# A change to a kernel

A Trainium2 kernel in raw Bass. Each change is traced through the code before it is run; then its result is given, and at the end why.

## The inputs

From the reference program:

~~~python
D_MODEL = 2048
BATCH = 1
SEQ = 1024
DEPTH = 1
DEC_BATCH = 8
DEC_SEQ = 16
PAST_LEN = 512
CHUNK = 64
QBLOCK = 128
D_ATTN = D_MODEL // 2
D_CONV = D_MODEL - D_ATTN
N_HEADS = 8
HEAD_DIM = D_ATTN // N_HEADS
N_KV_HEADS = 2
KV_GROUP = N_HEADS // N_KV_HEADS
KV_DIM = N_KV_HEADS * HEAD_DIM
N_IDX_HEADS = 16
IDX_DIM = 64
TOPK_MAX = 256
CONV_WIDTH = 3
RMS_EPS = 1e-6
SPLIT_SIZES = (D_ATTN, KV_DIM, KV_DIM, D_ATTN, N_IDX_HEADS * IDX_DIM, IDX_DIM, N_IDX_HEADS,
               D_CONV, D_CONV, D_CONV, D_CONV)
D_PROJ = 3 * D_ATTN + 2 * KV_DIM + N_IDX_HEADS * IDX_DIM + IDX_DIM + N_IDX_HEADS + D_CONV * 3
kernel_name = "hybrid_dsa_shortconv_stream_step"
_drawn_inputs = setup_inputs
def setup_inputs(seed: int = 0) -> dict:
    key = jax.random.key(seed)
    ks = jax.random.split(key, 12)
    f32 = jnp.float32
    return {
        "x_prompt": jax.random.normal(ks[0], (BATCH, SEQ, D_MODEL), f32),
        "x_sample": jax.random.normal(ks[1], (DEC_BATCH, DEC_SEQ, D_MODEL), f32),
        "cache_k": jax.random.normal(ks[2], (DEPTH, DEC_BATCH, PAST_LEN, N_KV_HEADS, HEAD_DIM), f32),
        "cache_v": jax.random.normal(ks[3], (DEPTH, DEC_BATCH, PAST_LEN, N_KV_HEADS, HEAD_DIM), f32),
        "cache_idx_k": jax.random.normal(ks[4], (DEPTH, DEC_BATCH, PAST_LEN, IDX_DIM), f32),
        "state_conv": jax.random.normal(ks[5], (DEPTH, DEC_BATCH, CONV_WIDTH - 1, D_CONV), f32),
        "g_pre": 1.0 + 0.05 * jax.random.normal(ks[6], (DEPTH, D_MODEL), f32),
        "w_in": jax.random.normal(ks[7], (DEPTH, D_MODEL, D_PROJ), f32) * D_MODEL ** -0.5,
        "w_conv": jax.random.normal(ks[8], (DEPTH, CONV_WIDTH, D_CONV), f32) * CONV_WIDTH ** -0.5,
        "w_out": jax.random.normal(ks[9], (DEPTH, D_MODEL, D_MODEL), f32) * D_MODEL ** -0.5,
        "g_post": 1.0 + 0.05 * jax.random.normal(ks[10], (DEPTH, D_MODEL), f32),
    }
def setup_inputs(seed=0):
    import zlib
    import numpy as np
    out = dict(_drawn_inputs(seed))
    spreads = {}
    factors = {}
    for name, (base, spread) in spreads.items():
        noise = np.random.default_rng([zlib.crc32(name.encode()), seed]).standard_normal(out[name].shape)
        drawn = base * np.exp(spread * noise) if base else spread * noise
        out[name] = __import__('jax').numpy.asarray(drawn.astype(out[name].dtype))
    for name, factor in factors.items():
        out[name] = (out[name] * factor).astype(out[name].dtype)
    return out
~~~

## The kernel

This version passes the check below. Parts that the changes do not touch are left out, as marked.

~~~python
from contextlib import ExitStack
import concourse.bass as bass
from concourse import mybir
F32 = mybir.dt.float32
F32R = mybir.dt.float32r
BF16 = mybir.dt.bfloat16
ALU = mybir.AluOpType
ACT = mybir.ActivationFunctionType
AX_X = mybir.AxisListType.X
P = 128
D = 2048
KT = D // P
SEQ, NB, NS = 1024, 8, 16
PAST = 512
T_A, T_B = 512 + NB * NS, 512
# ... lines 16 to 18 left out
TT = {"A": T_A // P, "B": T_B // P}
HD, IH, ID = 128, 16, 64
TOPK = 256
KEYS_S = PAST + NS
HALF_S = KEYS_S // 2
TOPK_S = min(TOPK, KEYS_S // 4)
PAD_S = -TOPK_S % 8
ROUNDS, ROUNDS_S = TOPK // 8, (TOPK_S + PAD_S) // 8
# ... lines 27 to 34 left out
_FIRST = ([("kiwi", 0, KI0)] + [("k", i, K0 + P * i) for i in range(2)] + [("v", i, V0 + P * i) for i in range(2)]
          + [("qi", i, QI0 + P * i) for i in range(8)] + [("q", i, Q0 + P * i) for i in range(8)])
_CONV = [t for c in range(8) for t in (("cg", c, CG0 + P * c), ("hc", c, HC0 + P * c),
# ... lines 38 to 44 stand in the diff
NT = len(TILES)
OUT_A, OUT_B = 2 * NP, 2 * NP + NO
PHASE_START = (0, NP, OUT_A, OUT_B)
PHASE_LAST = (NP - 1, OUT_A - 1, OUT_B - 1, NT - 1)
# ... lines 49 to 57 stand in the diff
EV_SPILLS = {}
TURN = {}
_c = [0, 0]
for _i, _t in enumerate(TILES):
    if _t[1] in BUFFERED:
        EV[_i] = len(EV)
        _c[EV[_i] % 2] += _t[1] in SPILLED
        EV_SPILLS[_i] = tuple(_c)
    if _t[1] in TURNED:
        TURN[_i] = len(TURN)
EV_TILE = {v: k for k, v in EV.items()}
def turned_before(n, group=None, kinds=TURNED):
# ... lines 70 to 75 stand in the diff
    return "A" if b < 4 else "B"
def pieces(b):
    n = P * (b + 1)
# ... lines 79 to 97 stand in the diff
    blocks = range(4) if group == "A" else range(4, 8)
    units = [(b, kv) for kv in range(2) for b in blocks]
    for i, (b, kv) in enumerate(units):
        if i == 0:
            out += [(("KK", group, 0), 2), (("QQ", *units[0]), 2)]
# ... lines 103 to 131 stand in the diff
    place([(("CHUNKS", 0), 1), (("CHUNKS", 1), 1), (("IK", "A"), 2)]
          + index_steps(2, US_A) + index_steps(3, US_A) + stream_index_steps(), 22, NP - 7)
    place([(("NX", i), 8) for i in range(5, 9)], NP - 6, NP - 1)
    softmax_b = softmax_steps("B", US_A)
    first = softmax_b[:3]
# ... lines 137 to 146 stand in the diff
TAIL = SLOTS * NT
SIDE = timetable()
ORDER = [s for slot in sorted(SIDE) for s in SIDE[slot]]
# ... lines 150 to 159 left out
    kind, n = step[0], NTH[step]
    same = [s for s in ORDER if s[0] == kind]
    before_it = ORDER[:POSITION[step]]
    if kind in ("KS", "QI") and n > 0:
# ... lines 164 to 173 left out
    if kind in ("IKS", "FIN") and n > 1:
# ... lines 175 to 183 left out
    kind = step[0]
# ... lines 185 to 188 left out
    group = step[1] if kind in ("IK", "KK", "VV") else group_of(step[1]) if kind in ("QI", "QQ") else "A"
# ... lines 190 to 201 left out
UNITS = sum(1 for s in ORDER if s[0] == "ZZ")
# ... lines 203 to 209 left out
def build(nc, x_prompt, x_sample, cache_k, cache_v, cache_idx_k, state_conv, g_pre, w_in, w_conv, w_out, g_post,
# ... lines 211 to 216 left out
    z_og = scratch("z_og", T_A, D)
    spill_to = {"q": z_q, "k": z_k, "kiwi": z_kiwi, "qi": z_qi, "ga": z_ga, "gb": z_mix[1024:D]}
    w_in_v = w_in[0].rearrange("(k p) e -> p k e", p=P)
    w_out_v = w_out[0].rearrange("(k p) e -> p k e", p=P)
# ... lines 221 to 227 left out
    with ExitStack() as ctx:
        def semaphores(names):
# ... lines 230 to 246 stand in the diff
            "z_dve")
        (sem_z_out, sem_qqs_ld, sem_ks_tr, sem_ks_cp, sem_ss_pe, sem_ss_max, sem_ss_nb, sem_ss_exp, sem_ss_norm,
         sem_ps_tr, sem_ps_cp, sem_pvs_pe, sem_vs_dve, sem_zs_out) = semaphores(
            "z_out qqs_ld ks_tr ks_cp ss_pe ss_max ss_nb ss_exp ss_norm ps_tr ps_cp pvs_pe vs_dve zs_out")
        (sem_o_ms, sem_o_rt, sem_o_rs, sem_fin, sem_fin_out, sem_dve_chain, sem_pool_chain) = semaphores(
            "o_ms o_rt o_rs fin fin_out dve_chain pool_chain")
        sem_w_ld = semaphore_ring("w_ld", RING)
        sem_evac = semaphore_ring("evac", 2)
        sem_ev_rdy = semaphore_ring("ev_rdy", 2)
        sem_ev_out = semaphore_ring("ev_out", 2)
        sem_nat_out = semaphore_ring("nat_out", 2)
# ... lines 258 to 265 left out
        def sb(name, shape, dt=F32, stack=ctx):
            return stack.enter_context(nc.sbuf_tensor(name, shape, dt))
        act_hi = sb("act_hi", [P, KT, T_A], F32R)
        act_lo = sb("act_lo", [P, KT, T_A], F32R)
        w_raw = sb("w_raw", [P, RING, KT // 2, P])
# ... lines 271 to 276 stand in the diff
        c_us = conv[:, 2440:2440 + NB * 18].rearrange("p (b t) -> p b t", b=NB)
        def z_place(g, k):
            ring, t = (4, 5)[g], (T_A, T_B)[g]
# ... lines 280 to 287 stand in the diff
        ident = sb("ident", [P, P])
        sel = sb("sel", [P, 112 + P])
        wcv = sb("wcv", [P, 3, 8])
        st = sb("st", [P, 8, 2 * NB])
# ... lines 292 to 298 stand in the diff
        x_stat = [[stat[:, 44 + 6 * u + i:45 + 6 * u + i] for i in range(4)] for u in range(2)]
        x_sums = [stat[:, 48 + 6 * u:50 + 6 * u] for u in range(2)]
        o_stat = [stat[:, 24 + 5 * i:29 + 5 * i] for i in range(4)]
        attention = ExitStack()
        F = sb("F", [P, 4096], F32, attention)
# ... lines 304 to 322 left out
        ikt, r_s = F[0:ID, 2560:2560 + KEYS_S], F[:, 3088:3088 + KEYS_S]
# ... lines 324 to 333 left out
        o_nat = sb("o_nat", [P, 4, D])
        fin_o = sb("fin_o", [P, 2, D])
# ... lines 336 to 341 stand in the diff
                return ps[:, a:a + 2, 0:T_A // 2], lambda t: t[:, 0:T_A].rearrange("p (a n) -> p a n", a=2)
            return ps[:, a, 0:T_B], lambda t: t[:, 0:T_B]
# ... lines 344 to 352 left out
        def _(sp):
            def spilled(group, kind, index):
                done = EV_SPILLS[tile_number(group, kind, index)]
                sp.wait_ge(sem_ev_out[0], 16 * done[0])
                sp.wait_ge(sem_ev_out[1], 16 * done[1])
            def load_weights(h):
# ... lines 359 to 373 stand in the diff
                    sp.wait_ge(sem_ik_lo, 1)
                    sp.wait_ge(sem_qi_lo, QI_A)
                rows = token_rows(x_prompt[0], xs, i)
                for c in range(2):
                    sp.dma_start(buf[c], rows[:, 1024 * c:1024 * (c + 1)]).then_inc(sem_x_ld[2 * slot + c], 16)
# ... lines 379 to 391 left out
            def spill(n):
                group, kind, index, _ = TILES[n]
                e, t, c = EV[n], TOKENS[group], COLUMN[group]
                sp.wait_ge(sem_ev_rdy[e % 2], e // 2 + 1)
                sp.dma_start(spill_to[kind][P * index:P * (index + 1), c:c + t], ev[:, e % 2, 0:t]
# ... lines 397 to 409 stand in the diff
                                   "v": (new_v_p[0, 0][:, index], new_v_s[0][:, :, index], P)}[kind]
                sp.dma_start(dst_p[rows].rearrange("(i p) d -> p i d", p=P), nat[:, 0:4, 0:w]
# ... lines 412 to 417 stand in the diff
                kind, n = step[0], NTH[step]
                if kind == "IK":
# ... lines 420 to 469 left out
                    sp.wait_ge(sem_ik_lo, 1 if group == "A" else 2)
# ... lines 471 to 531 left out
            def stores(step):
# ... lines 533 to 549 left out
                elif kind == "FIN":
                    i = step[1]
                    src = fin_o[:, i % 2] if i < 5 else o_nat[:, i - 5]
                    for c in range(2):
                        cut = slice(D // 2 * c, D // 2 * (c + 1))
                        sp.wait_ge(sem_fin, 2 * n + c + 1)
                        sp.dma_start(token_rows(y_prompt[0], ys, i)[:, cut], src[:, cut]).then_inc(sem_fin_out, 16)
            def load_final(i):
                sp.wait_ge(sem_z_out, 16 * UNITS)
                sp.wait_ge(sem_z_lo, 2 * KT)
# ... lines 560 to 566 stand in the diff
            sp.dma_start(gbc[:], g_pre[0:1, :].broadcast_to([P, D])).then_inc(sem_g_ld, 16)
# ... lines 568 to 580 left out
            for slot in range(TAIL + 1):
# ... lines 582 to 599 left out
                if n and s == 2 and TILES[n - 1][1] in SPILLED:
# ... lines 601 to 606 stand in the diff
                if slot == SLOTS * (OUT_A + 2):
                    sp.wait_ge(sem_hc_rdy, 16)
                    for c in range(8):
                        part = slice(P * c, P * c + P)
# ... lines 611 to 617 left out
            for step in SIDE[TAIL]:
# ... lines 619 to 624 stand in the diff
            sp.wait_ge(sem_z_out, 16 * UNITS)
            sp.wait_ge(sem_zs_out, 16)
            spilled("B", "ga", 7)
        @block.gpsimd
        def _(pool):
# ... lines 630 to 659 left out
        def _(pe):
# ... lines 661 to 680 left out
            def gemm(n, s):
                group = TILES[n][0]
                count = 2 if group == "A" else 1
                w = TOKENS[group] // count
                bank = 2 * (n % 2)
                if s == 0:
                    pe.wait_ge(sem_evac[n % 2], n // 2)
                steps, views = range(PER * s, PER * (s + 1)), range(count)
                if n == 0:
                    steps, views = range(2 * PER * (s % 4), 2 * PER * (s % 4 + 1)), (s // 4,)
                if s % 4 == 0 or n == 0:
                    pe.wait_ge(sem_w_lo, 2 * n + steps[0] // 8 + 1)
                if n == 0:
                    pe.wait_ge(sem_x_lo, 12 if s < 4 else NX_A)
# ... lines 695 to 702 stand in the diff
                            for x in views:
                                last = nc.tensor.matmul(ps[:, bank + x, 0:w], wt[:, r, k % 8], a[:, k, w * x:w * (x + 1)],
                                                        start=(k == 0 and wt is w_hi and a is act_hi),
# ... lines 706 to 713 stand in the diff
                for i in range(TT[TILES[n][0]]):
                    last = transpose(ps[:, a + i // 4, P * (i % 4):P * (i % 4) + P], ev[:, e % 2, P * i:P * i + P])
# ... lines 716 to 721 stand in the diff
                                                start=(i == 0), stop=(i == len(operands) - 1))
                return last
            def index_step(step):
                kind, n = step[0], NTH[step]
                if kind == "HEAD":
                    _, b, hp = step
                    pe.wait_ge(sem_ik_lo, NTH["IK", group_of(b)] + 1)
                    pe.wait_ge(sem_qi_lo, NTH["QI", b, hp // 4] + 1)
# ... lines 730 to 746 left out
                elif kind == "HS":
                    _, b, j = step
                    pe.wait_ge(sem_iks_cp, b + 1)
                    pe.wait_ge(sem_qs_ld, 16 * 25)
                    pe.wait_ge(sem_hs_r, n)
                    for x in range(2):
                        lhs = qs_v[:, b, 8 * j:8 * j + 8].rearrange("p h q -> p (h q)")
                        last = nc.tensor.matmul(ps[:, 4 + x, 0:HALF_S], lhs, ikt[:, HALF_S * x:HALF_S * (x + 1)],
# ... lines 755 to 765 stand in the diff
                for i, (lhs, rhs) in enumerate(((v_hi, pt_hi), (v_hi, pt_lo), (v_lo, pt_hi))):
                    last = nc.tensor.matmul(ps[:, 4, :], lhs[:, P * j:P * j + P], rhs[:, p % 2],
                                            start=(j == 0 and i == 0), stop=(j == count - 1 and i == 2))
                last.then_inc(sem_pv_pe, 1)
            def softmax_step(step):
# ... lines 771 to 775 left out
                    pe.wait_ge(sem_kk_lo, NTH["KK", group_of(b), kv] + 1)
                    pe.wait_ge(sem_s_max, max(n - 1, 0))
                    pe.wait_ge(sem_z_dve, u)
                    pe.wait_ge(sem_pt_lo, before(step, "PT"))
# ... lines 780 to 827 left out
                elif kind == "VS":
# ... lines 829 to 832 left out
                    for kv in range(2):
                        for t in range(5):
                            r = P if t < 4 else NS
                            v = (vs[:, t] if t < 4 else vs_new)[:, P * kv:P * kv + P]
                            last = nc.tensor.matmul(ps[:, 6, 64 * kv:64 * kv + 64], v,
                                                    pts[0:r, t, 64 * kv:64 * kv + 64], start=(t == 0), stop=(t == 4))
                    last.then_inc(sem_pvs_pe, 1)
            pe.wait_ge(sem_const, 1)
            for m in range(12):
# ... lines 842 to 848 stand in the diff
                if n and s == 1 and TILES[n - 1][1] in TURNED:
                    turn(n - 1)
                if n == NP - 1 and s % 2:
                    for i in range(4):
                        norm_unit(NX_A + 2 * (s - 1) + i)
# ... lines 854 to 860 stand in the diff
                return nc.scalar.activation(out, in_, ACT.Copy)
            def split_high(h):
                if h < 2 * NT:
                    act.wait_ge(sem_w_ld[h % RING], 16 * (h // RING + 1))
                    act.wait_ge(sem_gemm, max(h - RING + 1, 0))
                    copy(w_hi[:, h % RING], w_raw[:, h % RING]).then_inc(sem_w_hi, 1)
# ... lines 867 to 879 left out
            def unit_high(m):
# ... lines 881 to 883 left out
                if m >= NX_A:
                    passed(0, 4 * j + 3)
                copy(act_hi[:, 4 * j:4 * j + 4, t:t + P], ps[:, 4 + m % 4].rearrange("p (r t) -> p r t", r=4)
# ... lines 887 to 893 stand in the diff
                else:
                    act.wait_ge(sem_passed, 6 * phase + s + 1 - (s > 3))
            def z_high(g, k):
                m, t = k + KT * g, TOKENS["AB"[g]]
                passed(1 + g, k)
                place, loaded, count = z_place(g, k)
                act.wait_ge(loaded, count)
                copy(act_hi[:, k, 0:t], place).then_inc(sem_z_hi, 1)
            def evacuate(n):
# ... lines 903 to 906 left out
                if kind in BUFFERED and kind != "gb":
# ... lines 908 to 914 left out
                    if kind not in TURNED:
                        act.wait_ge(sem_ev_rdy[e % 2], e // 2 + 1)
                        act.sem_inc(sem_evac[n % 2], 1)
                elif kind == "cg":
                    act.wait_ge(sem_hc_rdy, c)
                    copy(like(c_cg), src).then_inc(sem_cg_rdy, 1)
                    act.wait_ge(sem_cg_rdy, c + 1)
                    act.sem_inc(sem_evac[n % 2], 1)
                elif kind == "gb":
                    act.wait_ge(sem_gb_used, c)
# ... lines 925 to 941 stand in the diff
                    w = 512 if step[1] == "A" else 1024
                    act.wait_ge(sem_ik_ld, 32 if step[1] == "A" else 96)
# ... lines 944 to 946 left out
                elif kind == "QI":
                    act.wait_ge(sem_qi_ld, 32 * (n + 1))
                    act.wait_ge(sem_head_pe, 2 * before(step, "HEAD"))
# ... lines 950 to 952 left out
                elif kind == "HEAD":
                    for odd in range(2):
                        act.wait_ge(sem_head_pe, 2 * n + 1 + odd)
                        v, _ = score_view(4 + 2 * odd, step[1])
                        nc.scalar.activation(v, v, ACT.Relu, scale=(ID * IH * 1.0) ** -0.5).then_inc(sem_relu, 1)
                elif kind == "IKS":
                    b = step[1]
                    act.wait_ge(sem_iks_tr, b + 1)
                    act.wait_ge(sem_hs_pe, 2 * b)
                    if b == 0:
# ... lines 963 to 968 stand in the diff
                    w = 512 if step[1] == "A" else 1024
# ... lines 970 to 976 left out
                    act.wait_ge(sem_pv_pe, before(step, "PT"))
# ... lines 978 to 1040 left out
            for slot in range(TAIL + SLOTS):
                n, s = divmod(slot, SLOTS)
                if n and s == 0:
# ... lines 1044 to 1051 stand in the diff
                if slot < TAIL:
                    for step in SIDE.get(slot, ()):
                        index_step(step)
                        softmax_step(step)
                        root_step(step)
# ... lines 1057 to 1066 stand in the diff
            chain = [0]
            def link(ins):
# ... lines 1069 to 1103 left out
            def z_low(g, k):
                m, t = k + KT * g, TOKENS["AB"[g]]
                dve.wait_ge(sem_z_hi, m + 1)
                low(act_lo[:, k, 0:t], z_place(g, k)[0], act_hi[:, k, 0:t]).then_inc(sem_z_lo, 1)
# ... lines 1108 to 1151 left out
            def conv_gate(n):
                group, _, c, _ = TILES[n]
                t, e = TOKENS[group], EV[n]
                dve.wait_ge(sem_gb_silu, c + 8 * (group == "B") + 1)
                out, turned = ev_free(e)
                dve.wait_ge(sem_ev_out[e % 2], out)
                dve.wait_ge(sem_nat_pe, turned)
# ... lines 1159 to 1161 left out
                dve.sem_inc(sem_gb_used, 1)
            def turned_out(n):
                group, kind, index, _ = TILES[n]
# ... lines 1165 to 1185 stand in the diff
                if kind == "kiwi":
                    w0 = 0 if group == "A" else 5
# ... lines 1188 to 1193 stand in the diff
                    w = 512 if step[1] == "A" else 1024
                    dve.wait_ge(sem_ik_hi, n + 1)
                    low(keys_lo[:, 0:w], raw[:, 0:w], keys_hi[:, 0:w]).then_inc(sem_ik_lo, 1)
                elif kind == "QI":
                    dve.wait_ge(sem_qi_hi, n + 1)
                    cut = (slice(64, 128), slice(1024 * step[2], 1024 * step[2] + 1024))
                    low(qv[cut], qraw[64:128, :], qv[cut]).then_inc(sem_qi_lo, 1)
# ... lines 1201 to 1216 left out
                elif kind == "TK":
# ... lines 1218 to 1222 left out
                        dve.wait_ge(sem_isum, 2 * before(step, "HEAD"))
# ... lines 1224 to 1227 left out
                    if last_rounds(step):
# ... lines 1229 to 1231 left out
                        dve.sem_inc(sem_mask, 1)
                elif kind == "CHUNKS":
                    w = P * (step[1] + 1)
                    dve.wait_ge(sem_mask_out, 16 * MASKS.index(step[1]))
                    link(nc.vector.memset(msk[:, 0, 0:w], 0.0))
                    link(nc.vector.memset(msk[0:64, 0, w - 64:w], NEG_MASK))
# ... lines 1238 to 1249 stand in the diff
            def divide(b, h, n):
                dve.wait_ge(sem_s_exp, n + 1)
                link(nc.vector.reciprocal(rs[:, h:h + 1], sm[:, h:h + 1]))
                p = p_all[:, h, 0:P * (b + 1)]
                nc.vector.tensor_scalar(p, p, rs[:, h:h + 1], None, ALU.mult).then_inc(sem_s_norm, 1)
# ... lines 1255 to 1272 left out
                        dve.wait_ge(sem_pt_pe, before(step, "PT"))
                        dve.wait_ge(sem_x_read, 9)
                        dve.wait_ge(sem_pvs_pe, before(step, "VS"))
                    v, like = score_view(4 + 2 * (h % 2), b)
                    nc.vector.tensor_tensor_reduce(out=like(p_all[:, h]), in0=v, in1=like(msk[:, NTH["QQ", b, kv] % 2]),
                                                   scale=1.0, scalar=-3.0e38, op0=ALU.add, op1=ALU.max,
                                                   accum_out=mx[:, h:h + 1]).then_inc(sem_s_max, 1)
# ... lines 1280 to 1291 left out
                    dve.wait_ge(sem_pv_pe, before(step, "PT"))
# ... lines 1293 to 1314 left out
                                            ).then_inc(sem_vs_dve, 1)
            def final_step(step):
# ... lines 1317 to 1323 stand in the diff
                    dve.wait_ge(sem_o_rt, n + 1)
                    link(inverse_root(o_stat))
# ... lines 1326 to 1345 left out
            for slot in range(TAIL + SLOTS):
# ... lines 1347 to 1351 left out
                if n and s == 1 and TILES[n - 1][1] == "gb":
# ... lines 1353 to 1358 stand in the diff
                if slot < TAIL:
                    for step in SIDE.get(slot, ()):
                        index_step(step)
                        softmax_step(step)
                        final_step(step)
# ... lines 1364 to 1373 stand in the diff
def final_slot(i):
# ... lines 1375 to 1394 left out
~~~

## The check

Each version is built for the chip and then run in the instruction-level simulator with its race detector on. The run must end, and the outputs must be finite and agree with the reference within bounds. A version can fail by a data race, a semaphore race, a deadlock, NaN or inf, wrong values, a read of memory that it has not written, or a refusal by the build. The simulator fills memory that was never written with NaN and refuses most reads of bytes that still belong to an earlier tile.

## Change 1, to the kernel above

~~~diff
--- before.py
+++ after.py
@@ -38,7 +38,8 @@
                                        ("bg", c, BG0 + P * c), ("gb", c, GB0 + P * c))]
 _GATE = [("ga", i, GA0 + P * i) for i in range(8)]
 PROJ = {"A": _FIRST + _CONV + _GATE, "B": _FIRST + _GATE[:6] + _CONV + _GATE[6:]}
-OUTP = [("o", i, P * i) for i in range(KT)]
+OUTP = [("o", i, 2 * P * (i // 2)) for i in range(KT)]
+OW, PAIRS = 2 * P, KT // 2
 NP, NO = len(PROJ["A"]), len(OUTP)
 TILES = ([("A", *t) for t in PROJ["A"]] + [("B", *t) for t in PROJ["B"]]
          + [("A", *t) for t in OUTP] + [("B", *t) for t in OUTP])
@@ -49,9 +50,9 @@
 SLOTS = 8
 PER = KT // SLOTS
 RING = 3
-TURNED = ("kiwi", "k", "v", "o")
+TURNED = ("kiwi", "k", "v")
 SPILLED = ("kiwi", "k", "qi", "q", "ga", "gb")
-BUFFERED = SPILLED + ("v", "o")
+BUFFERED = SPILLED + ("v",)
 def tile_number(group, kind, index):
     return next(n for n, t in enumerate(TILES) if t[:3] == (group, kind, index))
 EV = {}
@@ -70,6 +71,14 @@
     return sum(1 for x in TURN if x < n and TILES[x][1] in kinds and group in (None, TILES[x][0]))
 def block_column(b):
     return P * b + (P if b >= 4 else 0)
+def z_pieces(slot):
+    n, s = divmod(slot, SLOTS)
+    if n == PHASE_LAST[1]:
+        return [(0, 2 * s), (0, 2 * s + 1)]
+    late = [(1, k) for k in (0, 1, 2, 3, 4, 5, 6, 7)]
+    if n == PHASE_LAST[2]:
+        return late[2 * s:2 * s + 2] if s < 4 else [(1, 8 + s - 4)]
+    return [(1, 12 + s)] if n == PHASE_LAST[2] + 1 and s < 4 else []
 def mask_half(b):
     return int(b != "s" and b >= 4)
 def group_of(b):
@@ -79,19 +88,19 @@
     k = 1 if n <= 512 else 2
     return k, n // k
 US_A, US_B = 1.63, 1.30
-IKW, PAUSE = 3, 0
-TKF, FA, FB, FS = 1.1, 1.0, 1.2, 1.0
+W = dict(top=1.1, head=1.15, first=2, keys=3, s=0.6, norm=1, pt=1.4, zz=1.5, hs=2.5, iks=2, sa=1.0, sb=1.2, streams=1.0,
+         ks=2, ss=2, ps=1.5, start=1.5, at=0, nx=0)
 def index_steps(b, us):
     n = P * (b + 1)
     out = [(("QI", b, 0), 1)]
     for hp in range(IH // 2):
-        out += [(("HEAD", b, hp), (2 * (n + 60) / 960 * 1.15 + 0.3) / us)] + ([(("QI", b, 1), 0)] if hp == 2 else [])
-    out[-1] = (out[-1][0], out[-1][1] + 2 / us)
-    return out + [(("TK", b, r), TKF * 2 * 2 * (n + 190) / 960 / us) for r in range(0, ROUNDS, 2)]
+        out += [(("HEAD", b, hp), (2 * (n + 60) / 960 * W["head"] + 0.3) / us)] + ([(("QI", b, 1), 0)] if hp == 2 else [])
+    out[-1] = (out[-1][0], out[-1][1] + W["first"] / us)
+    return out + [(("TK", b, r), W["top"] * 2 * 2 * (n + 190) / 960 / us) for r in range(0, ROUNDS, 2)]
 def stream_index_steps():
     out = [(("QS",), 2)]
     for b in range(NB):
-        out += [(("IKS", b), 2), (("HS", b, 0), 2), (("SEL", b, 0), 0), (("HS", b, 1), 2), (("SEL", b, 1), 0)]
+        out += [(("IKS", b), W["iks"]), (("HS", b, 0), 1.5), (("HS", b, 1), W["hs"]), (("SEL", b), 0)]
     return out + [(("ISCS",), 1)] + [(("TK", "s", r), 2) for r in range(0, ROUNDS_S, 2)]
 def softmax_steps(group, us):
     out = []
@@ -103,29 +112,27 @@
         if b == blocks[0]:
             out += [(("VV", group, kv), 1)]
         n = P * (b + 1)
-        out += [(("S", b, kv, h), ((n + 60) / 960 + n / 1920 + 0.6) / us) for h in range(4)]
-        out += [(("NRM", b, kv), (1 + n / 1000) / us), (("PT", b, kv, 0), 1.4 / us)]
+        out += [(("S", b, kv, h), ((n + 60) / 960 + n / 1920 + W["s"]) / us) for h in range(4)]
+        out += [(("NRM", b, kv), (W["norm"] + n / 1000) / us), (("PT", b, kv, 0), W["pt"] / us)]
         if i + 1 < len(units):
             if b == blocks[-1]:
                 out += [(("KK", group, 1), 0)]
             out += [(("QQ", *units[i + 1]), 0)]
-        out += [(("PT", b, kv, j), 1.4 / us) for j in range(1, b + 1)]
-        out += [(("ZZ", b, kv), 1.5 / us)]
+        out += [(("PT", b, kv, j), W["pt"] / us) for j in range(1, b + 1)]
+        out += [(("ZZ", b, kv), W["zz"] / us)]
     return out
 def stream_softmax_steps():
     out = [(("QQS",), 1), (("KS", 0), 3)]
     for b in range(NB):
-        out += [(("SS", b), 2)] + ([(("KS", b + 1), 2)] if b + 1 < NB else []) + [(("PS", b), 1.5), (("VS", b), 1)]
+        out += [(("SS", b), W["ss"])] + ([(("KS", b + 1), W["ks"])] if b + 1 < NB else []) + [(("PS", b), W["ps"]), (("VS", b), 1)]
     return out + [(("ZS",), 1)]
 PLACED = [0]
 def timetable():
     side = {}
-    def place(steps, tile, end, pause=0):
+    def place(steps, tile, end):
         at = float(SLOTS * tile)
         at = max(at, float(PLACED[0]))
         for step, width in steps:
-            if SLOTS * pause <= at < SLOTS * (pause + 1):
-                at = SLOTS * (pause + 1)
             side.setdefault(min(int(at), SLOTS * end - 1), []).append(step)
             at += width
         PLACED[0] = at
@@ -137,10 +144,10 @@
     softmax_b = softmax_b[3:]
     cut = [s[0] for s in softmax_b].index(("ZZ", 7, 0)) + 1
     early = [s for s in softmax_b[:cut] if s[0] not in (("KK", "B", 1), ("QQ", 4, 1))]
-    place([(s, FA * w) for s, w in softmax_steps("A", US_B)] + [(s, FS * w) for s, w in stream_softmax_steps()], NP + 1.5, NP + 22)
-    place([(("IK", "B"), IKW)] + [s for b in range(4, 7) for s in index_steps(b, US_B)]
-          + index_steps(7, US_B)[:12] + [(s, 0) for s, _ in first] + index_steps(7, US_B)[12:] + [(s, w * FB) for s, w in early], NP + 17, 2 * NP + 3, PAUSE)
-    place([(("KK", "B", 1), 2), (("QQ", 4, 1), 2)] + [(s, w * FB) for s, w in softmax_b[cut:]], 2 * NP + 1.7, OUT_B - 1)
+    place([(s, W["sa"] * w) for s, w in softmax_steps("A", US_B)] + [(s, W["streams"] * w) for s, w in stream_softmax_steps()], NP + W["start"], NP + 22)
+    place([(("IK", "B"), W["keys"])] + [s for b in range(4, 7) for s in index_steps(b, US_B)]
+          + index_steps(7, US_B)[:12] + [(s, 0) for s, _ in first] + index_steps(7, US_B)[12:] + [(s, w * W["sb"]) for s, w in early], NP + 17, 2 * NP + 3)
+    place([(("KK", "B", 1), 2), (("QQ", 4, 1), 2)] + [(s, w * W["sb"]) for s, w in softmax_b[cut:]], 2 * NP + 1.7, OUT_B - 1)
     place([(("RMS", "A"), 3)] + [(("FIN", i), 16) for i in range(5)], OUT_B + 1, OUT_B + 14)
     side[TAIL] = [("RMS", "B")] + [("FIN", i) for i in range(5, 9)]
     return side
@@ -230,17 +237,17 @@
             return tuple(ctx.enter_context(nc.semaphore(name)) for name in names.split())
         def semaphore_ring(name, k):
             return [ctx.enter_context(nc.semaphore(f"{name}{i}")) for i in range(k)]
-        (sem_w_hi, sem_w_lo, sem_gemm, sem_passed, sem_nat_pe, sem_nat_cp, sem_nat_sq, sem_cg_rdy, sem_hc_rdy,
+        (sem_w_hi, sem_w_lo, sem_gemm, sem_passed, sem_nat_pe, sem_nat_cp, sem_nat_sq, sem_o_cp, sem_og_out, sem_cg_rdy, sem_hc_rdy,
          sem_gb_silu, sem_gb_used, sem_const, sem_wcv_ld, sem_st_ld, sem_g_ld) = semaphores(
-            "w_hi w_lo gemm passed nat_pe nat_cp nat_sq cg_rdy hc_rdy gb_silu gb_used const wcv_ld st_ld g_ld")
+            "w_hi w_lo gemm passed nat_pe nat_cp nat_sq o_cp og_out cg_rdy hc_rdy gb_silu gb_used const wcv_ld st_ld g_ld")
         (sem_x_ssq, sem_x_ms, sem_x_rt, sem_x_rs, sem_x_sc, sem_x_rdy, sem_x_half, sem_x_read, sem_x_tr, sem_x_hi, sem_x_lo, sem_cs_out, sem_z_hi,
          sem_z_lo) = semaphores(
             "x_ssq x_ms x_rt x_rs x_sc x_rdy x_half x_read x_tr x_hi x_lo cs_out z_hi z_lo")
         (sem_ik_ld, sem_ik_hi, sem_ik_lo, sem_qi_ld, sem_qi_hi, sem_qi_lo, sem_head_pe, sem_relu, sem_isum, sem_mask,
          sem_mask_out) = semaphores(
             "ik_ld ik_hi ik_lo qi_ld qi_hi qi_lo head_pe relu isum mask mask_out")
-        (sem_qs_ld, sem_iks_tr, sem_iks_cp, sem_hs_pe, sem_hs_r, sem_sel_pe, sem_iscs) = semaphores(
-            "qs_ld iks_tr iks_cp hs_pe hs_r sel_pe iscs")
+        (sem_qs_ld, sem_iks_tr, sem_iks_cp, sem_hs_pe, sem_hs_relu, sem_hs_r, sem_sel_pe, sem_iscs) = semaphores(
+            "qs_ld iks_tr iks_cp hs_pe hs_relu hs_r sel_pe iscs")
         (sem_kk_ld, sem_kk_hi, sem_kk_lo, sem_vv_ld, sem_vv_hi, sem_vv_lo, sem_qq_hi, sem_qq_lo, sem_s_pe, sem_s_max,
          sem_s_nb, sem_s_exp, sem_s_norm, sem_pt_pe, sem_pt_hi, sem_pt_lo, sem_pv_pe, sem_z_dve) = semaphores(
             "kk_ld kk_hi kk_lo vv_ld vv_hi vv_lo qq_hi qq_lo s_pe s_max s_nb s_exp s_norm pt_pe pt_hi pt_lo pv_pe "
@@ -271,6 +278,7 @@
         w_hi = sb("w_hi", [P, RING, KT // 2, P], F32R)
         w_lo = sb("w_lo", [P, RING, KT // 2, P], F32R)
         ev = sb("ev", [P, 2, T_A])
+        o_stage = ev[:].rearrange("p u t -> p (u t)").rearrange("p (i d) -> p i d", d=OW)
         conv = sb("conv", [P, 3072])
         c_cg, c_y, c_g = conv[:, 0:T_A], conv[:, T_A:2 * T_A], conv[:, 2 * T_A:3 * T_A]
         c_up = conv[:, 1920:1920 + 514]
@@ -280,8 +288,8 @@
             r = k % ring
             return conv[:, t * r:t * (r + 1)], sem_z_ld[r], 16 * (k // ring + 1 + (KT // 4 if g and r < 4 else 0))
         x_junk = [conv[:, 2048 + 512 * i:2560 + 512 * i].bitcast(BF16) for i in range(2)]
-        o_junk = [conv[:, 2592 + 64 * i:2656 + 64 * i].bitcast(BF16) for i in range(5)]
         nat = sb("nat", [P, 5, P])
+        o_junk = [nat[:, i].bitcast(BF16) for i in range(5)]
         gbc = sb("gbc", [P, D])
         wi_nat = sb("wi_nat", [P, 9, IH])
         wicol = sb("wicol", [P, 2, NB])
@@ -292,7 +300,7 @@
         cs = sb("cs", [P, 8, 2 + 2 * NB])
         u_prev = sb("u_prev", [P, 8, 2])
         top8 = sb("top8", [P, 8])
-        o_ssq = sb("o_ssq", [P, 5, KT])
+        o_ssq = sb("o_ssq", [P, 5, PAIRS])
         stat = sb("stat", [P, 64])
         mx, nb_, sm, rs = (stat[:, 4 * i:4 * i + 4] for i in range(4))
         mx_s, nb_s, sm_s, rs_s = (stat[:, 16 + i:17 + i] for i in range(4))
@@ -336,6 +344,13 @@
         fin_x = sb("fin_x", [P, 2, D])
         ps = ctx.enter_context(nc.psum_tensor("ps", [P, 8, 512], F32))
         block = ctx.enter_context(nc.Block())
+        def out_weights(w, h):
+            return w[:, h % RING].rearrange("p k e -> p (k e)").rearrange("p (k e) -> p k e", e=OW)
+        def out_half(pair, i):
+            return ((TT["A"] if pair < PAIRS else TT["B"]) * pair + i) % 8
+        def out_place(pair, i):
+            half = out_half(pair, i)
+            return ps[:, half // 2, OW * (half % 2):OW * (half % 2 + 1)]
         def tile_view(n):
             a = 2 * (n % 2)
             if TILES[n][0] == "A":
@@ -359,15 +374,18 @@
                 if h < 2 * NT:
                     sp.wait_ge(sem_w_lo, max(h - RING + 1, 0))
                     _, kind, _, col = TILES[h // 2]
-                    src = (w_out_v if kind == "o" else w_in_v)[:, KT // 2 * (h % 2):KT // 2 * (h % 2 + 1), col:col + P]
-                    sp.dma_start(w_raw[:, h % RING], src).then_inc(sem_w_ld[h % RING], 16)
+                    dst, src = w_raw[:, h % RING], w_in_v[:, KT // 2 * (h % 2):KT // 2 * (h % 2 + 1), col:col + P]
+                    if kind == "o":
+                        q = h % 4
+                        dst, src = out_weights(w_raw, h), w_out_v[:, KT // 4 * q:KT // 4 * (q + 1), col:col + OW]
+                    sp.dma_start(dst, src).then_inc(sem_w_ld[h % RING], 16)
             def load_x(i):
                 buf = xh[i % 5 % 4] if i < 5 else xh[i - 5]
                 slot = i % 5 % 4 if i < 5 else i - 5
                 if i == 4:
                     sp.wait_ge(sem_x_read, 1)
                 if i in (5, 6):
-                    sp.wait_ge(sem_sel_pe, 2 * NB)
+                    sp.wait_ge(sem_sel_pe, NB)
                 if i == 7:
                     sp.wait_ge(sem_gb_used, 8)
                 if i == 8:
@@ -397,13 +415,7 @@
                              ).then_inc(sem_ev_out[e % 2], 16)
             def store_turned(n):
                 group, kind, index, _ = TILES[n]
-                if kind == "o" and group == "B":
-                    return
                 sp.wait_ge(sem_nat_cp, TURN[n] + 1)
-                if kind == "o":
-                    sp.dma_start(z_og[:, P * index:P * (index + 1)].rearrange("(i p) d -> p i d", p=P), nat[:]
-                                 ).then_inc(sem_nat_out[0], 16)
-                    return
                 rows = slice(0, 512) if group == "A" else slice(512, 1024)
                 dst_p, dst_s, w = {"kiwi": (new_ik_p[0, 0], new_ik_s[0], ID),
                                    "k": (new_k_p[0, 0][:, index], new_k_s[0][:, :, index], P),
@@ -412,6 +424,10 @@
                              ).then_inc(sem_nat_out[0], 16)
                 if group == "A":
                     sp.dma_start(dst_s.rearrange("b t d -> (b t) d"), nat[:, 4, 0:w]).then_inc(sem_nat_out[1], 16)
+            def store_product(n):
+                c = TILES[n][3]
+                sp.wait_ge(sem_o_cp, TILES[n][2] // 2 + 1)
+                sp.dma_start(z_og[:, c:c + OW].rearrange("(i p) d -> p i d", p=P), o_stage).then_inc(sem_og_out, 16)
             def key_columns(z, group):
                 return [z[:, 0:512]] if group == "A" else [z[:, 0:512], z[:, T_A:T_A + 512]]
             def index_loads(step):
@@ -560,7 +576,7 @@
                 sp.wait_ge(sem_fin, 2 * min(max(i - 1, 0), 5))
                 sp.wait_ge(sem_fin_out, 32 * (max(i - 1, 0) if i < 5 else i - 3 if i > 6 else 0))
                 if i < 5:
-                    sp.wait_ge(sem_nat_out[0], 16 * turned_before(OUT_B))
+                    sp.wait_ge(sem_og_out, 16 * PAIRS)
                     sp.dma_start(fin_o[:, i % 2], z_og[P * i:P * (i + 1)]).then_inc(sem_fx_ld[final_slot(i)], 16)
                 sp.dma_start(residual(i), token_rows(x_prompt[0], xs, i)).then_inc(sem_fx_ld[final_slot(i)], 16)
             load_x(0)
@@ -601,6 +617,8 @@
                     spill(n - 1)
                 if n and s == 4 and TILES[n - 1][1] in TURNED:
                     store_turned(n - 1)
+                if OUT_A < n <= OUT_B and s == 2 and TILES[n - 1][2] % 2:
+                    store_product(n - 1)
                 if slot == SLOTS * NP + 16:
                     sp.wait_ge(sem_x_rdy, 9)
                     sp.dma_start(gbc[:], g_post[0:1, :].broadcast_to([P, D])).then_inc(sem_g_ld, 16)
@@ -619,6 +637,7 @@
                 stores(step)
             sp.wait_ge(sem_cs_out, 16 * 16)
             sp.wait_ge(sem_fin_out, 32 * 9)
+            sp.wait_ge(sem_og_out, 16 * PAIRS)
             sp.wait_ge(sem_nat_out[0], 16 * turned_before(OUT_B))
             sp.wait_ge(sem_nat_out[1], 16 * turned_before(NP))
             sp.wait_ge(sem_mask_out, 16 * len(MASKS))
@@ -695,8 +714,6 @@
                 for k in steps:
                     if n == NP and k % 4 == 0:
                         pe.wait_ge(sem_x_lo, NX_A + k + 4)
-                    if n in (OUT_A, OUT_B):
-                        pe.wait_ge(sem_z_lo, k + 1 + KT * (n == OUT_B))
                     r = (2 * n + k // 8) % RING
                     for wt, parts in ((w_hi, (act_hi, act_lo)), (w_lo, (act_hi,))):
                         for a in parts:
@@ -706,8 +723,33 @@
                                                         stop=(k == KT - 1 and wt is w_lo))
                 if s % 4 == 3 and n or n == 0 and s in (5, 7):
                     last.then_inc(sem_gemm, 1)
-                elif n in PHASE_LAST[:3]:
+                elif n in PHASE_LAST[:2]:
                     last.then_inc(sem_passed, 1)
+            def out_gemm(n, s):
+                group, _, index, _ = TILES[n]
+                tiles, pair = TT[group], index // 2 + PAIRS * (group == "B")
+                quarter, h = 2 * (index % 2) + s // 4, 2 * n + s // 4
+                if s % 4 == 0:
+                    pe.wait_ge(sem_w_lo, h + 1)
+                if quarter == 0 and s == 0:
+                    pe.wait_ge(sem_evac[0], NP)
+                    pe.wait_ge(sem_nat_sq, max(pair - 1, 0))
+                units = ([(k, i) for k in range(4) for i in range(3)] + [(k, i) for k in range(4) for i in range(3, tiles)])
+                for x, (k, i) in enumerate(units[tiles * (s % 4):tiles * (s % 4 + 1)]):
+                    kk = 4 * quarter + k
+                    if quarter == 0 and k == 0 and i == 3:
+                        pe.wait_ge(sem_evac[1], NP)
+                        pe.wait_ge(sem_nat_sq, pair)
+                    if pair % PAIRS == 0 and i == 0:
+                        pe.wait_ge(sem_z_lo, kk + 1 + KT * (group == "B"))
+                    z = slice(P * i, P * (i + 1))
+                    opens = i == 0 or out_half(pair, i) % 2 == 0
+                    closes = i == tiles - 1 or out_half(pair, i) % 2 == 1
+                    for part, (a, wt) in enumerate(((act_hi, w_hi), (act_lo, w_hi), (act_hi, w_lo))):
+                        last = nc.tensor.matmul(out_place(pair, i), a[:, kk, z], out_weights(wt, h)[:, k],
+                                                start=(kk == 0 and part == 0 and opens), stop=(kk == KT - 1 and part == 2 and closes))
+                if s % 4 == 3:
+                    last.then_inc(sem_gemm, 1)
             def turn(n):
                 e, a = EV[n], 2 * (n % 2)
                 pe.wait_ge(sem_ev_rdy[e % 2], e // 2 + 1)
@@ -716,6 +758,7 @@
                 last.then_inc(sem_nat_pe, 1)
             def score_product(b, bank, operands):
                 k, c = pieces(b)
+                c = max(c, 2 * P)
                 for x in range(k):
                     for i, (lhs, rhs) in enumerate(operands):
                         last = nc.tensor.matmul(ps[:, bank + x, 0:c], lhs, rhs[:, c * x:c * (x + 1)],
@@ -755,11 +798,11 @@
                                                 start=True, stop=True)
                     last.then_inc(sem_hs_pe, 1)
                 elif kind == "SEL":
-                    _, b, j = step
-                    pe.wait_ge(sem_hs_r, n + 1)
+                    b = step[1]
+                    pe.wait_ge(sem_hs_r, 2 * (b + 1))
                     for x in range(2):
                         last = nc.tensor.matmul(ps[:, 6 + x, 0:HALF_S], sel[:, 112 - NS * b:112 - NS * b + P],
-                                                r_s[:, HALF_S * x:HALF_S * (x + 1)], start=(n == 0), stop=(n == 2 * NB - 1))
+                                                r_s[:, HALF_S * x:HALF_S * (x + 1)], start=(b == 0), stop=(b == NB - 1))
                     last.then_inc(sem_sel_pe, 1)
             def value_product(p, j, count):
                 pe.wait_ge(sem_pt_lo, p + 1)
@@ -842,7 +885,10 @@
                 norm_unit(m)
             for slot in range(TAIL):
                 n, s = divmod(slot, SLOTS)
-                gemm(n, s)
+                if TILES[n][1] == "o":
+                    out_gemm(n, s)
+                else:
+                    gemm(n, s)
                 if slot < 4:
                     norm_unit(12 + 2 * s)
                     norm_unit(13 + 2 * s)
@@ -854,7 +900,6 @@
                 for step in SIDE.get(slot, ()):
                     index_step(step)
                     softmax_step(step)
-            turn(NT - 1)
         @block.scalar
         def _(act):
             def copy(out, in_):
@@ -887,7 +932,9 @@
                      ).then_inc(sem_x_hi, 1)
             def passed(phase, k):
                 s = k // PER
-                if s == SLOTS - 1:
+                if phase == 2:
+                    act.wait_ge(sem_gemm, 2 * PHASE_LAST[2] + max(k // 4 - 1, 0))
+                elif s == SLOTS - 1:
                     act.wait_ge(sem_gemm, 2 * PHASE_LAST[phase] + 2)
                 elif s == 3:
                     act.wait_ge(sem_gemm, 2 * PHASE_LAST[phase] + 1)
@@ -925,17 +972,20 @@
                     nc.scalar.activation(like(c_g), src, ACT.Silu).then_inc(sem_gb_silu, 1)
                     act.wait_ge(sem_gb_silu, c + 1)
                     act.sem_inc(sem_evac[n % 2], 1)
-            def turned_squares(n):
-                a = 2 * (n % 2)
-                act.wait_ge(sem_nat_cp, TURN[n] + 1)
-                if TILES[n][:3] == ("B", "o", 0):
+            def product_squares(n):
+                group, _, index, _ = TILES[n]
+                pair = index // 2 + PAIRS * (group == "B")
+                act.wait_ge(sem_o_cp, pair + 1)
+                act.wait_ge(sem_nat_sq, pair)
+                if pair == 0:
+                    act.wait_ge(sem_nat_out[0], 16 * turned_before(NT))
+                    act.wait_ge(sem_nat_out[1], 16 * turned_before(NP))
+                if pair == PAIRS:
                     act.wait_ge(sem_o_ms, 1)
-                for i in range(TT[TILES[n][0]]):
-                    last = nc.scalar.activation(o_junk[i], ps[:, a + i // 4, P * (i % 4):P * (i % 4) + P], ACT.Square,
-                                                accum_out=o_ssq[:, i, TILES[n][2]:TILES[n][2] + 1])
+                for i in range(TT[group]):
+                    last = nc.scalar.activation(o_junk[i], out_place(pair, i), ACT.Square,
+                                                accum_out=o_ssq[:, i, index // 2:index // 2 + 1])
                 last.then_inc(sem_nat_sq, 1)
-                act.wait_ge(sem_nat_sq, TURN[n] - TURN[OUT_A] + 1)
-                act.sem_inc(sem_evac[n % 2], 1)
             def index_step(step):
                 kind, n = step[0], NTH[step]
                 if kind == "IK":
@@ -963,6 +1013,9 @@
                         act.wait_ge(sem_qs_ld, 16 * 25)
                     copy(ikt[:, PAST:KEYS_S], ik_new[:, NS * b:NS * (b + 1)])
                     copy(ikt[:, 0:PAST], ps[0:ID, 4, :]).then_inc(sem_iks_cp, 1)
+                elif kind == "HS" and step[2] == 1:
+                    act.wait_ge(sem_hs_pe, n + 1)
+                    nc.scalar.activation(ps[:, 4:6, 0:HALF_S], ps[:, 4:6, 0:HALF_S], ACT.Relu).then_inc(sem_hs_relu, 1)
             def softmax_step(step):
                 kind, n = step[0], NTH[step]
                 if kind == "KK":
@@ -1044,8 +1097,8 @@
                     evacuate(n - 1)
                 if n < NT and s in (0, 4):
                     split_high(2 * n + s // 4 + RING - 1)
-                if n and s == 2 and TILES[n - 1][1] == "o":
-                    turned_squares(n - 1)
+                if n and s == 0 and TILES[n - 1][1] == "o" and TILES[n - 1][2] % 2:
+                    product_squares(n - 1)
                 if n == NP - 1 and s % 2:
                     for i in range(4):
                         unit_high(NX_A + 2 * (s - 1) + i)
@@ -1057,10 +1110,8 @@
                         if step[0] == "NX":
                             squares(step[1])
                             root(step[1])
-                for g in range(2):
-                    if n == PHASE_LAST[1 + g]:
-                        z_high(g, 2 * s)
-                        z_high(g, 2 * s + 1)
+                for g, k in z_pieces(slot):
+                    z_high(g, k)
             root_step(("RMS", "B"))
         @block.vector
         def _(dve):
@@ -1165,21 +1216,8 @@
                 m, a, k = TURN[n], 2 * (n % 2), TT[TILES[n][0]]
                 dve.wait_ge(sem_nat_pe, m + 1)
                 first = ps[:, a].rearrange("p (i d) -> p i d", i=4)
-                if (group, kind) != ("B", "o"):
-                    dve.wait_ge(sem_nat_out[0], 16 * m)
-                    dve.wait_ge(sem_nat_out[1], 16 * turned_before(n, "A", TURNED[:3]))
-                if kind == "o":
-                    if n == OUT_A:
-                        dve.wait_ge(sem_g_ld, 32)
-                    if n == OUT_B:
-                        dve.wait_ge(sem_z_out, 16 * UNITS)
-                    g = gbc[:, P * index:P * (index + 1)]
-                    if group == "A":
-                        nc.vector.tensor_tensor(nat[:, 4], ps[:, a + 1, 0:P], g, ALU.mult)
-                    out = nat[:, 0:4] if group == "A" else o_nat[:, :, P * index:P * (index + 1)]
-                    nc.vector.tensor_tensor(out, first, g.unsqueeze(1).broadcast_to([P, 4, P]), ALU.mult
-                                            ).then_inc(sem_nat_cp, 1)
-                    return
+                dve.wait_ge(sem_nat_out[0], 16 * m)
+                dve.wait_ge(sem_nat_out[1], 16 * turned_before(n, "A"))
                 if k == 5:
                     nc.vector.tensor_copy(nat[:, 4], ps[:, a + 1, 0:P])
                 link(nc.vector.tensor_copy(nat[:, 0:4], first))
@@ -1188,6 +1226,23 @@
                     link(nc.vector.tensor_copy(wi_nat[:, w0:w0 + k], nat[:, 0:k, ID:ID + IH]))
                 dve.sem_inc(sem_nat_cp, 1)
                 dve.sem_inc(sem_evac[n % 2], 1)
+            def product_out(n):
+                group, _, index, c = TILES[n]
+                pair = index // 2 + PAIRS * (group == "B")
+                dve.wait_ge(sem_gemm, 2 * n + 2)
+                if pair == 0:
+                    dve.wait_ge(sem_g_ld, 32)
+                    dve.wait_ge(sem_ev_out[0], 16 * EV_SPILLS[max(EV)][0])
+                    dve.wait_ge(sem_ev_out[1], 16 * EV_SPILLS[max(EV)][1])
+                    dve.wait_ge(sem_nat_pe, len(TURN))
+                if group == "A":
+                    dve.wait_ge(sem_og_out, 16 * pair)
+                if pair == PAIRS:
+                    dve.wait_ge(sem_z_out, 16 * UNITS)
+                for i in range(TT[group]):
+                    out = o_stage[:, i] if group == "A" else o_nat[:, i, c:c + OW]
+                    last = nc.vector.tensor_tensor(out, out_place(pair, i), gbc[:, c:c + OW], ALU.mult)
+                last.then_inc(sem_o_cp, 1)
             def index_step(step):
                 kind, n = step[0], NTH[step]
                 if kind == "IK":
@@ -1238,12 +1293,18 @@
                     dve.sem_inc(sem_mask, 1)
                 elif kind == "HS":
                     _, b, j = step
-                    dve.wait_ge(sem_hs_pe, n + 1)
-                    dve.wait_ge(sem_sel_pe, n)
-                    nc.vector.tensor_scalar(r_s.rearrange("p (a n) -> p a n", a=2), ps[:, 4:6, 0:HALF_S], 0.0,
-                                            wicol[:, j, b:b + 1], ALU.max, ALU.mult).then_inc(sem_hs_r, 1)
+                    out, v, wi = r_s.rearrange("p (a n) -> p a n", a=2), ps[:, 4:6, 0:HALF_S], wicol[:, j, b:b + 1]
+                    if j == 0:
+                        dve.wait_ge(sem_hs_pe, n + 1)
+                        dve.wait_ge(sem_sel_pe, b)
+                        nc.vector.tensor_scalar(out, v, 0.0, wi, ALU.max, ALU.mult).then_inc(sem_hs_r, 1)
+                    else:
+                        dve.wait_ge(sem_hs_relu, b + 1)
+                        dve.wait_ge(sem_hs_r, n)
+                        nc.vector.scalar_tensor_tensor(out=out, in0=v, scalar=wi, in1=out, op0=ALU.mult, op1=ALU.add
+                                                       ).then_inc(sem_hs_r, 1)
                 elif kind == "ISCS":
-                    dve.wait_ge(sem_sel_pe, 2 * NB)
+                    dve.wait_ge(sem_sel_pe, NB)
                     nc.vector.memset(isc[:, KEYS_S:KEYS_S + PAD_S], 3.0e38)
                     nc.vector.tensor_copy(isc[:, 0:KEYS_S].rearrange("p (a n) -> p a n", a=2), ps[:, 6:8, 0:HALF_S]
                                           ).then_inc(sem_iscs, 1)
@@ -1317,7 +1378,7 @@
                 kind, n = step[0], NTH[step]
                 if kind == "RMS":
                     k = TT[step[1]]
-                    dve.wait_ge(sem_nat_sq, KT * (n + 1))
+                    dve.wait_ge(sem_nat_sq, PAIRS * (n + 1))
                     dve.wait_ge(sem_fin, 10 * n)
                     link(nc.vector.tensor_reduce(o_stat[0][:, 0:k], o_ssq[:, 0:k, :], AX_X, ALU.add))
                     nc.vector.tensor_scalar(o_stat[1], o_stat[0], 1.0 / D, EPS, ALU.mult, ALU.add).then_inc(sem_o_ms, 1)
@@ -1353,6 +1414,8 @@
                     conv_gate(n - 1)
                 if n and s == 2 and TILES[n - 1][1] in TURNED:
                     turned_out(n - 1)
+                if n and s == 0 and TILES[n - 1][1] == "o" and TILES[n - 1][2] % 2:
+                    product_out(n - 1)
                 if n == NP - 1 and s % 2:
                     for i in range(4):
                         unit_low(NX_A + 2 * (s - 1) + i)
@@ -1364,10 +1427,8 @@
                         if step[0] == "NX":
                             mean_square(step[1])
                             normalise_x(step[1])
-                for g in range(2):
-                    if n == PHASE_LAST[1 + g]:
-                        z_low(g, 2 * s)
-                        z_low(g, 2 * s + 1)
+                for g, k in z_pieces(slot):
+                    z_low(g, k)
             for step in SIDE[TAIL]:
                 final_step(step)
 FIN_LOADS = [32 * (i // 2 + 1) if i < 5 else 16 for i in range(9)]
~~~

### Trace

1. Hunks in order.
 - OUTP columns become 256 wide, one per two tiles. "o" leaves TURNED and BUFFERED. `z_pieces` is new.
 - Timetable widths move into `W`. SEL becomes one step per stream.
 - Semaphores `o_cp`, `og_out` and `hs_relu` are added. `o_stage` aliases `ev`; `o_junk` moves to `nat`; `o_ssq` shrinks to PAIRS.
 - `out_weights`, `out_half` and `out_place` are new. Weight loads, `store_product` and `load_final` change.
 - PE gains `out_gemm`, a 256-column minimum in `score_product`, and a new SEL.
 - ACT gains `passed(2)`, `product_squares` and a stream Relu.
 - DVE gains `product_out` and an accumulating HS. RMS waits PAIRS.

2. Constants: NP = 21 + 32 + 8 = 61, OUT_A = 122, OUT_B = 138, NT = 154, and PHASE_LAST = (60, 121, 137, 153). Is the weight quarter right? `q = h % 4` with h = 244 at tile 122 gives 0, and h = 276 at tile 138 gives 0. Tile 123 takes h 246 and 247, quarters 2 and 3. The view is 8·128 = 1024 elements as 4 by 256, and `w_out_v` supplies 4 row blocks of 256 columns. `out_gemm` uses `kk = 4 * quarter + k` with `[:, k]`, which agrees with the load.

3. Does `out_gemm` cover every unit? For A there are 12 + 8 = 20 units per half, five per slot over four slots; for B 12 + 4 = 16, four per slot. Both cover. The output is [128 tokens, 256], lhsT is 128 columns of `a`, and rhs is F32R like lhsT. A's fifth token tile is columns 512 to 640, the streams. Shapes are legal.

4. Do the accumulation flags work? `opens = i == 0 or out_half(pair, i) % 2 == 0`. Pair 0 has halves 0 to 4. Half 0 clears bank 0 before half 1's first write, half 2 clears bank 1 before half 3, and half 4 clears bank 2. Pair 1 has halves 5, 6, 7, 0, 1: half 5 starts bank 2, half 6 starts bank 3, and half 0 starts bank 0. Half 5's start clears bits in bank 2 while half 4 holds a finished sum. The Trainium skill's PSUM page says only bits are cleared, not data. No open group loses its sum, so the numbers hold.

5. May PE enter those banks while the previous pair is read? For pair 1, quarter 0: `pe.wait_ge(sem_nat_sq, max(pair - 1, 0))` waits for 0, and the stronger `pe.wait_ge(sem_nat_sq, pair)` comes only at `i == 3`. So i = 0, 1, 2 over k = 0 to 3 run first, in halves 5, 6, 7. Half 5 is bank 2, columns 256 to 511.
 Pair 0's i = 4 is half 4, which is bank 2, columns 0 to 255. `product_out` reads it once `sem_gemm` reaches 2·123 + 2 = 248, and `product_squares` reads it after `sem_o_cp`. PE at tile 124 waits only for its weights and `sem_nat_sq >= 0`; x = 0 is i = 0 in bank 2. Nothing orders these against the DVE or ACT read.

6. Does that repeat? Pair 2 has halves 2, 3, 4, 5, 6 and waits for 1 first. Its i = 2 writes half 4 of bank 2 while pair 1's half 5 may be under read. Pair 7 has halves 3 to 7. Pair 8's i = 2 writes half 2 of bank 1, beside half 3, after waiting for 7. The bytes are disjoint in each case, because three halves really are free; the bank is not. The Trainium skill's PSUM page says a TensorE write and a ScalarE or VectorE read of one bank and quadrant collide even on disjoint columns, and asks for guarding by bank. All 128 partitions take part.

7. Do they overlap in time? DVE starts five products when tile 123 ends, and PE issues pair 1's 36 early matmuls at that same point. DVE's fifth product falls among them, with ACT's five squares after it. Overlap is likely if weights are ready, and unordered in any case.

8. Entry to the phase: `sem_evac[0] >= 61` and `[1] >= 61` match tiles 0 to 121. Pair 0 touches banks 0 and 1 before the second wait, and tile 121 used banks 2 and 3. `evacuate` lines 903 to 906 are left out, but the printed branches do nothing for "o".

9. Is `ev` free for `o_stage`? 2·640 = 1280 = 5·256 floats. `product_out` waits all spills through `EV_SPILLS[max(EV)]` and all turns through `len(TURN)`. Later A pairs wait `16 * pair` of `sem_og_out`. This closes.

10. Is `nat` free for `o_junk`? 128 floats make 256 bf16. Pair 0 waits `sem_nat_out[0]` at 16·10 and `[1]` at 16·5, the number of turned tiles and of A turned tiles. Later squares wait `sem_nat_sq, pair`. Closed.

11. Do the z pieces overwrite operands? In tile 137, k 0 to 7 wait 274, after quarters 0 and 1; k 8 to 11 wait 275; k 12 to 15 in tile 138 wait 276. PE waits `kk + 1 + KT` in pair 8. ACT's splits precede these and need no later product, so there is no cycle in the printed lines.

12. RMS: `sem_nat_sq` reaches 8 after A. Pair 8's squares wait `sem_o_ms` 1, which DVE sends from tile 139, before the squares at tile 140. `load_final` waits 128 of `sem_og_out`, eight stores at 16 each, the last at tile 138, s = 2. The counts close.

13. Stream HS: j = 0 writes `r_s` after `sem_sel_pe >= b`. PE's j = 1 product waits `hs_r` 2b + 1; ACT Relu waits `sem_hs_pe` 2b + 2; DVE waits `hs_relu` b + 1 and adds in place after `hs_r` 2b + 1. SEL waits 2b + 2. For b = 7 the last value is 16. One PSUM input is used, which is legal. Linear SEL gives the same sum, and the ISCS and load_x waits become NB.

14. `c = max(c, 2 * P)` widens only b = 0 (and not b = 1, already 256). Key tensors are written 512 wide by the IK copy, and readers use the narrower view. No unwritten bytes appear for IK; the KK copy lines are left out.

15. Weighing: arithmetic, counts and byte reuse close. What stands is PE writing a bank whose other half DVE and ACT still read, first at pair 1 in bank 2, from a wait counted in halves rather than banks. The forecast is a PSUM bank conflict. The doubt is whether the detector looks at banks or only at bytes, since the bytes never overlap.

Verdict before the run: it fails with a data race (chance of passing: 42 in 100).

### Result

The version failed with a data race.

~~~text
PsumBankConflict: PSUM bank conflict (core 0): DVE READ(ps) and the earlier PE WRITE(ps) both use PSUM bank 2, partitions 0-31, and nothing orders them: the earlier instruction is PE instruction #10364 and engine DVE is only synchronized with PE instructions through #10343.
Prior Instruction I-13998 :  PE Matmult out=[dt.float32@ps_set+1280:[[4096, 128], [1, 256]]] in=[dt.float32r@w_lo_set+2560:[[3072, 128], [1, 256]], dt.float32r@act_hi_set+1280:[[10240, 128], [1, 128]]] start_tensor_calc=False stop_tensor_calc=False tile_size=(128, 128) tile_position=(0, 0) 
Current Instruction I-23193 : DVE TensorTensor out=[dt.float32@ev_set+1024:[[1280, 128], [1, 256]]] in=[dt.float32@ps_set+1024:[[4096, 128], [1, 256]], dt.float32@gbc_set:[[2048, 128], [1, 256]]] op=AluOpType.mult  update:S[o_cp]++1
~~~

## Trying a fix

Step 5 found it. DVE reads `ps_set+1024`, half 4 of pair 0, into `ev_set+1024`; the PE write at `ps_set+1280` is half 5, pair 1's i = 0 at k = 2. Both use bank 2. PE's early tiles must avoid every bank of the preceding pair, which also mends step 6's cases.

~~~diff
--- before.py
+++ after.py
@@ -735,8 +735,11 @@
                     pe.wait_ge(sem_evac[0], NP)
                     pe.wait_ge(sem_nat_sq, max(pair - 1, 0))
-                units = ([(k, i) for k in range(4) for i in range(3)] + [(k, i) for k in range(4) for i in range(3, tiles)])
+                first = pair % 2 if group == "A" else 0
+                early = (first, first + 1)
+                late = [i for i in range(tiles) if i not in early]
+                units = [(k, i) for k in range(4) for i in early] + [(k, i) for k in range(4) for i in late]
                 for x, (k, i) in enumerate(units[tiles * (s % 4):tiles * (s % 4 + 1)]):
                     kk = 4 * quarter + k
-                    if quarter == 0 and k == 0 and i == 3:
+                    if quarter == 0 and k == 0 and i == late[0]:
                         pe.wait_ge(sem_evac[1], NP)
                         pe.wait_ge(sem_nat_sq, pair)
~~~

Odd A pairs start with i = 1, 2 and all others with i = 0, 1, one whole bank the preceding pair never used; everything else follows `sem_nat_sq >= pair`. Unit counts stay 20 and 16. Even halves still open their banks before odd ones, and pairs 0 and 8 still meet i = 0 first for `sem_z_lo`. The awaited squares need no later PE work. The main doubt is a second fault, in buffer reuse or left-out lines, hidden by the first. Chance of passing: 72 in 100.

The patched version passed the check.

The pass confirms that unordered bank 2 was the fault and shows no second one; the patched version was not run on a chip. It cures the fault and keeps some overlap, but pairs from 1 on now run 24 matmuls before the second wait instead of 36. From pair 9 on, i = 2 waits although its bank is not the preceding pair's. The mends at pairs 2 and 8 were not tested alone.

## Why change 1 failed

What decides the case is that PSUM is guarded by bank and quadrant: unordered access by two engines is a fault even on disjoint columns. The rule comes from the message and from the Trainium skill's PSUM page, where such a collision was measured with wrong reads, so on a chip the reads could return wrong data if the two overlap. Before the change each output tile had its banks to itself, and `pe.wait_ge(sem_evac[n % 2], n // 2)` held PE until `turned_squares` had released them.

The trace in hindsight. The forecast was right. Step 5 decided it, and the pair it named is the one the check refused. Step 7's 36 early matmuls recount as 4·3·3, and the reported one is the 21st, since 10343 + 21 = 10364.

Two statements are false, harmlessly. Step 5 says PE at tile 124 "waits only for its weights and `sem_nat_sq >= 0`"; the code also has `pe.wait_ge(sem_evac[0], NP)`, a count of 61 already met at tile 122. Step 8 says tile 121 "used banks 2 and 3"; it is a B tile, for which `gemm` has `count` 1, so it wrote bank 2 alone.

Step 15's doubt is settled: the check goes by bank, not by bytes. Step 14's "readers use the narrower view" and step 8's view of `evacuate` rest partly on left-out lines. The failing run stopped at DVE's read, so ACT's overlap and the later pairs of step 6 were not reached there; the patched version ran to its end with them ordered.

To carry over. When a change packs accumulators into half banks of PSUM and reuses them in rotation, check the release waits per bank and not per half: a free half is not writable while another engine may still read or write its neighbour in the same bank and quadrant.
